# A change to a kernel

A Trainium2 kernel in raw Bass. Each change is traced through the code before it is run; then its result is given, and at the end why.

## The inputs

From the reference program:

~~~python
D_MODEL = 1024
BATCH = 1
SEQ = 256
DEPTH = 2
HEAD_DIM = 64
A_WIDTH = D_MODEL // 2
A_HEADS = A_WIDTH // HEAD_DIM
DILATED_BRANCHES = ((128, 1), (512, 4), (2048, 16))
BLOCK = 128
B_WIDTH = D_MODEL // 2
B_GROUPS = 4
B_GROUP_CH = B_WIDTH // B_GROUPS
CHUNK = 128
C_WIDTH = D_MODEL // 2
CONV_WIDTH = 31
D_WIDTH = D_MODEL // 2
D_HEADS = D_WIDTH // HEAD_DIM
N_BUCKETS = 32
MAX_DISTANCE = 2048
N_GROUPS = 4
EXPERTS_PER_GROUP = 4
N_EXPERTS = N_GROUPS * EXPERTS_PER_GROUP
EXPERT_TOP_K = 2
D_EXPERT = D_MODEL // 2
EPS = 1e-6
NEG = -1e30
N_EVEN = (DEPTH + 1) // 2
N_ODD = DEPTH // 2
DEPTH_2 = 1
GRID_W = 64
D_A = D_MODEL
A_BLOCKS = 16
A_BW = D_A // A_BLOCKS
CONV_W = 4
RG_C = 8.0
N_HEADS = 16
D_B = N_HEADS * HEAD_DIM
WIN_R = 8
WIN_C = 16
IN_SPLITS = (D_A, D_A, D_B, D_B, D_B, D_B, D_MODEL, D_MODEL)
IN_COLS = sum(IN_SPLITS)
_drawn_inputs = setup_inputs
def setup_inputs(seed=0):
    out = dict(first_inputs(seed))
    for name, value in second_inputs(seed + 1).items():
        if name != "x":
            out[name + "_2"] = value
    return out
def setup_inputs(seed=0):
    import zlib
    import numpy as np
    out = dict(_drawn_inputs(seed))
    spreads = {}
    factors = {'ev_gmlp_ln_g': 3.842,
     'ev_gmlp_ln_b': 8.0,
     'ev_b_s': 2.827,
     'od_b_dw': 7.937,
     'od_conv_ln_g': 2.678,
     'od_conv_ln_b': 8.0,
     'moe_b_group': 8.0,
     'moe_b_router': 8.0,
     'g_pre_2': 3.391,
     'b_r_f_2': 50.764,
     'b_i_f_2': 29.635,
     'b_r_b_2': 59.419,
     'b_i_b_2': 29.833,
     'rpb_2': 8.0,
     'g_final_2': 8.53,
     'conv_b_2': 4.234}
    for name, (base, spread) in spreads.items():
        noise = np.random.default_rng([zlib.crc32(name.encode()), seed]).standard_normal(out[name].shape)
        drawn = base * np.exp(spread * noise) if base else spread * noise
        out[name] = __import__('jax').numpy.asarray(drawn.astype(out[name].dtype))
    for name, factor in factors.items():
        out[name] = (out[name] * factor).astype(out[name].dtype)
    return out
~~~

## The kernel

This version passes the check below. Parts that the changes do not touch are left out, as marked.

~~~python
from contextlib import ExitStack
import numpy as np
import concourse.bass as bass
from concourse import mybir
F32 = mybir.dt.float32
BF16 = mybir.dt.bfloat16
I32 = mybir.dt.int32
ALU = mybir.AluOpType
ACT = mybir.ActivationFunctionType
AX = mybir.AxisListType.X
P = 128
D = 1024
KT = D // P
S = 256
# ... lines 15 to 91 left out
def program(nc, a, out):
    ctx = ExitStack()
    with ctx:
        named = {}
        def sem(name):
            if name not in named:
                named[name] = ctx.enter_context(nc.semaphore(name))
            return named[name]
# ... lines 100 to 119 left out
        rgc = sb("rgc", [P, 48])
# ... lines 121 to 124 left out
        ps = [ctx.enter_context(nc.psum_tensor(f"bank{n}", [P, 512], F32)) for n in range(8)]
        def at(kb, *shape):
            n = int(np.prod(shape))
            v = arena[:, int(kb * 256):int(kb * 256) + n]
            if len(shape) == 2:
                v = v.rearrange("p (a b) -> p a b", b=shape[1])
            if len(shape) == 3:
                v = v.rearrange("p (a b c) -> p a b c", b=shape[1], c=shape[2])
            return v
        xn = at(0, TT, D)
        hT = at(8, KT, S)
# ... lines 136 to 149 left out
        crs = at(56.5, S)
        e_sb, sp_sb, att_sb = at(57.5, 4, 384), at(69.5, 4, 384), at(66.5, 2, 384)
        neg_ge, neg_ones = at(82, P), at(82.5, P)
        gate_diag, logit_parts = at(44, D), at(48, S)
        rt = at(24, 1024)
        sel = rt[:, 960:980]
        is_slot = at(28, TT, 2, P)
        pick, pick_g = at(30, TT, P), at(31, TT, P)
        x_cur, g_cur, silu_g = at(56, KT, P), at(60, S), at(61, HW)
        x_squares, z_squares = at(16, TT, D), at(24, TT, D)
        hid, hidT, y_pair = at(64, HW), at(66, 4, P), at(68, D)
        o_w = [at(24, 4096), at(40, 4096), at(56, 4096)]
        o_hidT, o_silu = at(16, 4, S), at(20, 4, S)
        fn_bc = at(72, D)
        zbT = at(0, KT, S)
        xa_raw = at(36, KT, 3 + S)
        gaT = at(36, KT, S)
        xc = at(44.5, KT, S)
        gbT = at(44.5, KT, S)
        yaT = at(52.5, KT, S)
        rg_t, rg_ti, rg_root = ([at(66.5 + 2 * n + w, S) for w in range(2)] for n in range(3))
# ... lines 171 to 177 stand in the diff
        ge = kc[:, K_GE:K_GE + P]
        lt = kc[:, K_LT:K_LT + P]
        ones = kc[:, K_ONE:K_ONE + P]
        low_diag = kc[:, K_NEG:K_NEG + P]
        bias_dram = nc.dram_tensor("bias_rows_dram", (8, 384), F32, kind="Internal").ap()
        rpb_dram = nc.dram_tensor("rpb_rows_dram", (16, 7, P), F32, kind="Internal").ap()
        rpb_pad, rpb_back = at(67, 7, P), at(70.5, 7, P)
        gates_dram = nc.dram_tensor("gate_rows_dram", (3, D), F32, kind="Internal").ap()
        affine_dram = nc.dram_tensor("affine_rows_dram", (LAYERS, 2, D), F32, kind="Internal").ap()
        def by_row(v):
            return v.rearrange("p (a k) -> p k a", k=KT)
        def bc(ap, shape):
            return ap.to_broadcast(shape)
        loaded = [sem(f"ring_loaded{n}") for n in range(RING)]
        bank_full = [sem(f"bank_full{n}") for n in range(4)]
        bank_free = [sem(f"bank_free{n}") for n in range(4)]
        unit_done = sem("unit_done")
        dense = {}
        for name in ("ev0 ev1 ev2 ev4 ev3 mixA evo0 evo1 gateB "
                     "od0 od1 od2 od3 od4 odo0 odo1 gateD "
                     "in0 in1 in4 in6 in8 in2 in3 in10 in11 in12 in13 in5 in7 in9 "
# ... lines 199 to 233 left out
        beside_near = {0: "in3", 1: "in10", 2: "in11", 3: "in12", 4: "in13", 5: "in5", 6: "in7", 7: "in9",
# ... lines 235 to 249 left out
            def wait(self):
                self.eng.wait_ge(self.sem, self.n)
# ... lines 252 to 269 left out
        rows = [(0, rows_of(a["b_ada"]), 96), (96, rows_of(a["b_c_2"]), 24), (120, rows_of(a["c"]), 8)]
        place = CV_C2
        for name, n in (("c_2", 8), ("norm1_g", 16), ("norm2_g", 16), ("g_pre_2", 8), ("od_b_dw", 4),
                        ("od_conv_ln_g", 4), ("od_conv_ln_b", 4), ("conv_b_2", 8), ("b_r_f_2", 8),
                        ("b_i_f_2", 8), ("b_r_b_2", 8), ("b_i_b_2", 8), ("lam_f_2", 8), ("lam_b_2", 8)):
            rows.append((place, rows_of(a[name]), n))
            place += n
        assert place == CV_DW
        n_first = len(rows)
        for j in range(4):
            rows.append((2 * P + CONV * j, a["od_w_dw"][0, :, j * P:(j + 1) * P], CONV))
        rows.append((3 * P, rows_of(a["conv_w_2"][0]), 32))
        ready_rows = {"urgent": rows[0:3], "norms": rows[3:n_first], "taps": rows[n_first:]}
# ... lines 283 to 333 left out
        def _(pe):
# ... lines 335 to 350 left out
            def by_channel(name, rhs, halves=(0, 1), arrived=lambda k: None):
                if 0 in halves:
                    held[name] = weights()
                w = held[name]
                for b in halves:
                    k0 = bank_of(name, b)
                    for t in range(2):
                        c = (2 * b + t) * P
                        for k in range(KT):
                            if b == 0 and t == 0:
                                arrived(k)
                            mm = pe.matmul(ps[k0][:, t * S:(t + 1) * S], w[:, k, c:c + P], rhs[:, k, :],
                                           start=(k == 0), stop=(k == KT - 1))
                    mm.then_inc(unit_done if b else bank_full[k0], 1)
# ... lines 365 to 470 left out
            def turn_rows(which, blocks):
                rows_wait(pe, which)
                for n, rows in blocks:
                    mm = pe.transpose(ps[5][:, n * P:n * P + rows], stage[0:rows, n, :], ident[0:rows, 0:rows])
# ... lines 475 to 493 left out
            def scores(h):
# ... lines 495 to 499 left out
                p0 = 64 * (h % 2)
                q, k = qT[p0:p0 + 64, h // 2 % 4, :], kT[p0:p0 + 64, h // 2 % 4, :]
# ... lines 502 to 522 left out
            def stick_values(p):
                pe.wait_ge(sem("probsT_ready"), 8 + 2 * p + 2)
                bank = stick_bank(2 * p)
                outs = [bank[64 * half:64 * half + 64, 0:S] for half in range(2)]
                vs = [v_tok[:, :, 64 * (2 * p + half):64 * (2 * p + half) + 64] for half in range(2)]
                for half in range(2):
                    pe.matmul(outs[half], vs[half][:, 0, :], att_sb[:, half, 0:S], start=True, stop=True)
                for half in range(2):
                    mm = pe.matmul(outs[half][:, P:S], vs[half][:, 1, :], att_sb[:, half, S:S + P], start=False, stop=True,
# ... lines 532 to 543 left out
            def turn_near(h):
                n = 16 + h
                pe.wait_ge(sem("probs_ready"), n + 1)
                if h % 2:
                    pe.wait_ge(sem("probsT_ready"), n)
# ... lines 549 to 554 left out
            def pair_values(p):
                pe.wait_ge(sem("probsT_ready"), 16 + 2 * p + 2)
# ... lines 557 to 569 left out
            def values(n, h):
                pe.wait_ge(sem("probsT_ready"), n + 1)
# ... lines 572 to 576 left out
            def experts(layer):
# ... lines 578 to 582 left out
                for r in range(2):
                    for g in range(4):
                        state_there(2 * layer + 1)(4 * r + g)
                        mm = pe.matmul(ps[4][32 * g:32 * g + 32, 0:S], rw[:, 4 * r + g, :], hT[:, 4 * r + g, :],
# ... lines 587 to 645 left out
                def chunks(bank, lhs, k, m0, cut, n, start, stop):
                    s0 = (first + m0) % RING
                    for g in range(CHUNKS):
                        col, e = CHUNK * g, int(g >= n)
                        mm = pe.matmul(bank[col:col + CHUNK, :], lhs[:, k, col:col + CHUNK], ring[:, (s0 + e) % RING, cut],
                                       start=start, stop=stop, tile_position=(0, col))
                    return mm
                def gate_up(j, n):
                    pe.wait_ge(sem("x_cur_act"), j + (done + 1))
                    for bank, m0 in ((4, 0), (5, 2)):
                        landed(m0, j)
                        landed(m0 + 1, j)
                        for k in range(KT):
                            if bank == 4 and k == 4:
                                pe.wait_ge(sem("x_cur_dve"), j + (done + 1))
                            mm = chunks(ps[bank], x_cur, k, m0, slice(k * 512, k * 512 + 512), n,
# ... lines 662 to 694 left out
                def down(j, n):
                    pe.wait_ge(sem("hidT_ready"), j + (done + 1))
                    for half in range(2):
                        for f in range(4):
                            mm = chunks(ps[6 + half], hidT, f, 4,
                                        slice(f * D + half * 512, f * D + half * 512 + 512), n,
# ... lines 701 to 746 left out
            def late_experts(layer):
                with pe.Fori(0, LATE) as j:
                    there = pe.value_load(late[0:1, layer, 0, bass.ds(j, 1)], min_val=0, max_val=1)
                    with pe.If(there > 0):
                        for m, w in enumerate(o_w[:2]):
                            pe.wait_ge(sem(f"o_loaded{layer}{m}"), j * 16 + 16)
                            wv = w.rearrange("p (k c) -> p k c", c=512)
                            for c in range(4):
                                for k in range(KT):
                                    mm = pe.matmul(ps[2 * m + c // 2][:, (c % 2) * S:(c % 2) * S + S],
                                                   wv[:, k, c * P:(c + 1) * P], hT[:, k, :],
# ... lines 758 to 770 left out
            by_channel("ev0", hT, arrived=state_there(0))
            pe.wait_ge(sem("cv_ready"), 2)
            turn_rows("taps", ((2, 124), (3, 32)))
            by_channel("ev1", hT)
# ... lines 775 to 791 left out
            def beside_turn(h):
                if h < 2:
                    quarter_by_token("ev4", hT, 2 * h)
# ... lines 795 to 797 left out
                elif h < 5:
                    quarter_by_channel("ev3", hT, 2 * h - 6)
# ... lines 800 to 805 left out
            def beside_values(h):
                if h < 2:
                    quarter_by_token("ev4", hT, 2 * h + 1)
                elif h == 2:
                    group_main(1, (3,))
                elif h < 5:
                    if h == 3:
                        group_columns(1)
                    quarter_by_channel("ev3", hT, 2 * h - 5)
# ... lines 815 to 818 left out
            by_token("ev2", hT, first_dilated)
# ... lines 820 to 841 left out
            by_channel("od0", hT, arrived=state_there(2))
            by_channel("od1", hT)
            group_main(4)
            by_channel("od2", hT)
            group_columns(4)
            by_channel("od3", hT)
            group_main(5)
            def first_scores():
# ... lines 850 to 855 left out
                for ct in range(4):
                    mm = pe.matmul(ps[4][:, S:2 * S], ones, cacc[:, ct, :], start=(ct == 0), stop=(ct == 3))
                mm.then_inc(sem("conv_sums_full"), 1)
            by_token("od4", hT, first_scores)
# ... lines 860 to 867 left out
            for ct in range(4):
                mm = pe.matmul(ps[2][:, S:2 * S], ones, csq[:, ct, :], start=(ct == 0), stop=(ct == 3))
# ... lines 870 to 875 left out
            for part in (range(4, 8), range(4)):
                for b in range(TT):
                    k0 = bank_of("odo0", b)
                    for k in part:
                        if b == 0 and k >= 4:
                            pe.wait_ge(sem("o_taken"), 8 + 2 * (k - 3))
                        elif b == 0 and k == 0:
                            pe.wait_ge(sem("conv_ready"), 2)
                        mm = pe.matmul(ps[k0][:, :], oT[:, k, b * P:(b + 1) * P], w[:, k, :], start=(k == 4), stop=(k == 3))
                    if part[0] == 0:
                        mm.then_inc(unit_done if b else bank_full[k0], 1)
            by_token("odo1", oT, arrived=first_tile(3))
            group_main(6, (0, 1))
            turn_tile(3, 1)
            experts(1)
            state_turned(1)
            by_channel("in0", hT, arrived=state_there(4))
            by_channel("in1", hT)
            by_channel("in4", hT)
            last_columns()
            by_channel("in6", hT)
# ... lines 897 to 936 stand in the diff
                turn_near(h0)
                if p == 6:
                    pe.wait_ge(sem("ya_ready"), KT)
                by_channel(name, yaT if name.startswith("pa") else hT, (0,))
                turn_near(h1)
                if p < 7:
                    pair_scores(p + 1)
                by_channel(name, yaT if name.startswith("pa") else hT, (1,))
                if p == 4:
                    taken(pe, "in9")
                pair_values(p)
            def heads_there(k):
                if k in (0, 6, 7):
                    pe.wait_ge(sem("yb_ready"), (1, 2, 3)[(0, 6, 7).index(k)])
            def merged_there(b, k):
                if b == 0 and k % 2 == 0:
                    pe.wait_ge(sem("merged_ready"), k // 2 + 1)
            by_channel("pb0", oT, arrived=heads_there)
            by_channel("pb1", oT)
            by_token("wo0", gaT, arrived=merged_there)
            by_token("wo1", gaT)
        @block.scalar
        def _(act):
            step = Steps(act, "act_steps")
# ... lines 961 to 984 left out
            def normalise():
                root(small[:, RSTD:RSTD + 2], "ms_ready", "root_ready")
                act.wait_ge(sem("rstd_ready"), 1)
                act.activation(xn[:, 1, :], x[:, 1, :], ACT.Copy, scale=small[:, RSTD + 1:RSTD + 2])\
                   .then_inc(sem("xn_ready_act"), 1)
            def turned():
                act.wait_ge(sem("gain_ready"), 1)
                for b in (0, 2):
                    act.wait_ge(sem("turned"), b + 1)
                    for k in (2 * b, 2 * b + 1):
                        act.activation(hT[:, k, :], ps[b][:, (k % 2) * S:(k % 2 + 1) * S], ACT.Identity,
                                       bias=mod[:, k:k + 1], scale=gs[:, 0, 0, k:k + 1]).then_inc(sem("hT_act"), 1)
            def square_half(t, h, squares):
                act.activation(half_of(squares, t, h), half_of(x, t, h), ACT.Square, scale=1.0 / 32, accum_out=sq(t, h))\
                   .then_inc(sem("x_sum"), 1)
            def tile_root(t, no, last_sum):
                act.wait_ge(sem("pre_ready"), 2 * no + t + 1)
                act.activation(of_tile(ROOT, t), last_sum, ACT.Sqrt, bias=of_tile(PRE, t)).then_inc(sem("tile_root"), 1)
            def tile_out(r, t):
# ... lines 1004 to 1010 left out
                for k in range(4):
                    ins = act.activation(hT[:, k, t * P:(t + 1) * P], turned_bank(r, t, 0)[:, k * P:(k + 1) * P],
                                         ACT.Identity, bias=mod[:, sh + k:sh + k + 1], scale=gs[:, r, 0, k:k + 1])
                    if t == 1:
                        ins.then_inc(sem("hT_act"), 1)
            def second_tile(r):
# ... lines 1017 to 1022 left out
                act.activation(dst, src, ACT.Copy, scale=of_tile(INV, 1)).then_inc(sem("xn_act"), 1)
            def state_norm(r):
                no = r - 1
                for t in range(TT):
                    for h in range(2):
                        act.wait_ge(sem("x_half"), 4 * no + 2 * t + h + 1)
                        square_half(t, h, x_squares)
                        if r == 4:
                            act.wait_ge(sem("z_half"), 2 * t + h + 1)
                            act.activation(half_of(z_squares, t, h), half_of(xn, t, h), ACT.Square, scale=1.0 / 32,
# ... lines 1033 to 1048 left out
            def take(name, b, dst, func=ACT.Copy, scale=1.0):
                src, free = full_at(act, name, b)
                v = src[:, :].rearrange("p (a b) -> p a b", b=dst.shape[2]) if len(dst.shape) == 3 else src[:, :]
                act.activation(dst, v, func, scale=scale).then_inc(free, 1)
            def both(name, dst, func=ACT.Copy, scale=1.0):
                take(name, 0, dst[:, 0:2, :], func, scale)
                take(name, 1, dst[:, 2:4, :], func, scale)
# ... lines 1056 to 1059 left out
            def softmax_exp(kind):
# ... lines 1061 to 1065 left out
                for m in range(2):
# ... lines 1067 to 1069 left out
                    ins = act.activation(p[:, m * S:m * S + width[m]], p[:, m * S:m * S + width[m]], ACT.Exp,
                                         bias=small[:, c:c + 1], **kw)
# ... lines 1072 to 1074 left out
            def softplus_log(h):
# ... lines 1076 to 1079 left out
                act.activation(e_sb[:, b, :], e_sb[:, b, :], ACT.Ln, bias=1.0).then_inc(sem("log_ready"), 1)
            def stick_exp(h):
                act.wait_ge(sem("probsT_full"), 8 + h + 1)
                act.activation(att_sb[:, h % 2, :], stick_bank(h)[:, 0:384], ACT.Exp)\
                   .then_inc(sem("probsT_ready"), 1)
# ... lines 1085 to 1087 left out
            def turned_probs(n, width):
                act.wait_ge(sem("probsT_full"), n + 1)
                act.copy(prT[:, 0:width], ps[5][:, 0:width]).then_inc(sem("probsT_ready"), 1)
            def turned_near(h):
                n = 16 + h
                act.wait_ge(sem("probsT_full"), n + 1)
                act.copy(near_prT[h % 2], ps[5][:, :]).then_inc(sem("probsT_ready"), 1)
# ... lines 1095 to 1097 left out
            def head_out(n, h):
                act.wait_ge(sem("o_full"), n + 1)
                p0 = 64 * (h % 2)
                act.copy(oT[p0:p0 + 64, h // 2, :], ps[6 + n % 2][p0:p0 + 64, 0:S]).then_inc(sem("o_taken"), 1)
            def early_diagonals(name):
# ... lines 1103 to 1105 left out
                for k in range(KT):
                    ins = act.activation(gate_diag[:, k * P:(k + 1) * P], ident, ACT.Copy,
                                         scale=mod[:, c0 + k:c0 + k + 1])
# ... lines 1109 to 1112 left out
            def experts(layer):
# ... lines 1114 to 1123 left out
                def tokens_taken(j):
                    sh = (24, 72)[layer]
                    act.wait_ge(sem("gather_full"), 2 * j + (2 * done + 1))
                    for k in range(4):
                        ins = act.activation(x_cur[:, k, :], ps[6][:, k * P:(k + 1) * P], ACT.Identity,
                                             bias=mod[:, sh + k:sh + k + 1],
                                             scale=gs[:, 2 * layer + 1, 0, k:k + 1])
# ... lines 1131 to 1178 left out
            act.activation(rgt[:, 0:16], rgt[:, 0:16], ACT.Exp, scale=-1.0).then_inc(sem("setup_ready"), 1)
            take("ev0", 0, qT[:, 0:2, :], scale=0.125)
# ... lines 1181 to 1229 left out
            both("od1", glT, ACT.Tanh, 0.5)
            group_copy(4)
            act.preload_act_table_set("natural_log_exp_and_others")
            both("od2", qT, scale=0.125)
# ... lines 1234 to 1242 left out
            for p in range(4):
# ... lines 1244 to 1252 left out
                if p == 2:
# ... lines 1254 to 1256 left out
                    act.activation(crs, crs, ACT.Exp, scale=-0.5).then_inc(sem("root_ready"), 1)
            act.wait_ge(sem("conv_steps"), 3)
            for ct in range(4):
                ins = act.activation(oT[:, ct, :], cacc[:, ct, :], ACT.Silu,
                                     bias=cv[:, CV_LNB + ct:CV_LNB + ct + 1], scale=cv[:, CV_LNG + ct:CV_LNG + ct + 1])
# ... lines 1262 to 1266 left out
            act.preload_act_table(ACT.Sqrt)
            some = late_flag(1)
            state_norm(4)
            go_on(1, some)
            for t in range(TT):
                tile_out(4, t)
            root(small[:, RSTD:RSTD + 2], "ms_ready", "root_ready", 4)
            for i, name in enumerate(("in0", "in1")):
                for b in range(2):
                    c = 4 * i + 2 * b
                    take(name, b, xa_raw[:, c:c + 2, 2:2 + S])
            both("in4", qT, scale=0.125)
            both("in6", kT)
            tokens("in8", v_tok)
            def half_tanh(name, dst, signal=None):
                for b in range(2):
                    if signal is None:
                        take(name, b, dst[:, 2 * b:2 * b + 2, :], ACT.Tanh, 0.5)
                        continue
                    src, _ = full_at(act, name, b)
                    act.activation(dst[:, 2 * b:2 * b + 2, :], src[:, :].rearrange("p (a b) -> p a b", b=S),
# ... lines 1288 to 1300 stand in the diff
                step(act.activation(rg_decay[way], t, ACT.Exp, scale=rgt[:, c:c + 1], bias=rgt[:, c:c + 1]))
                step(act.activation(t, t, ACT.Tanh, scale=rgc[:, c:c + 1], bias=rgc[:, c:c + 1]))
            def recurrence_roots():
                step.wait()
                for way in range(2):
                    act.activation(rg_root[way], rg_t[way], ACT.Sqrt).then_inc(sem("rg_root_ready"), 1)
            def evict(name):
                if name in ("in2", "in3"):
                    i = int(name[2:]) - 2
                    half_tanh(name, yaT[:, 4 * i:4 * i + 4, :], "z_tanh")
                if name in ("in10", "in11"):
                    i = int(name[2:]) - 10
                    half_tanh(name, zbT[:, 4 * i:4 * i + 4, :], "z_tanh")
                if name in ("in12", "in13"):
                    i = int(name[2:]) - 12
                    half_tanh(name, gaT[:, 4 * i:4 * i + 4, :])
                if name == "in5":
                    act.wait_ge(sem("scores_full"), 16 + 8)
                    both("in5", qT, scale=0.125)
                if name == "in7":
                    both("in7", kT)
                if name == "in9":
                    act.wait_ge(sem("o_full"), 16 + 8)
                    tokens("in9", v_tok)
                if name in ("in14", "in15"):
                    act.wait_ge(sem("ya_ready"), KT)
                    i = int(name[2:]) - 14
                    half_tanh(name, gbT[:, 4 * i:4 * i + 4, :])
            act.wait_ge(sem("rgc_ready"), 1)
            head[0] = 16
            for half in range(2):
                softmax_exp("near")
            for p in range(8):
# ... lines 1334 to 1357 stand in the diff
            act.preload_act_table(ACT.Sqrt)
            no = 4
            for n, (t, h) in enumerate(((0, 0), (1, 0), (0, 1))):
                act.wait_ge(sem("x_half"), 4 * no + n + 1)
                square_half(t, h, x_squares)
            act.wait_ge(sem("x_sum"), 4 * no + 3)
            tile_root(0, no, sq(0, 1))
            act.wait_ge(sem("x_half"), 4 * no + 4)
            square_half(1, 1, x_squares)
            act.wait_ge(sem("x_sum"), 4 * no + 4)
            tile_root(1, no, sq(1, 1))
            act.wait_ge(sem("tile_inv"), 2 * no + 2)
            act.activation(xg[:, 0:512], xg[:, 0:512], ACT.Copy, scale=of_tile(INV, 1)).then_inc(sem("out_1_act"), 1)
            act.wait_ge(sem("out_1_act"), 1)
            act.dma_start(out.rearrange("b (t p) d -> p (b t) d", p=P)[:, 1, 0:512], xg[:, 0:512])\
               .then_inc(sem("out_sent"), 16)
        @block.vector
        def _(dve):
            step = Steps(dve, "dve_steps")
            def stt(out_, in0, scalar, in1, op0, op1):
                return dve.scalar_tensor_tensor(out_, in0, scalar, in1, op0, op1)
# ... lines 1379 to 1395 left out
            def turned():
                dve.wait_ge(sem("gain_ready"), 1)
                for b in (1, 3):
                    dve.wait_ge(sem("turned"), b + 1)
                    for k in (2 * b, 2 * b + 1):
                        dve.tensor_scalar(hT[:, k, :], ps[b][:, (k % 2) * S:(k % 2 + 1) * S],
                                          gs[:, 0, 0, k:k + 1], mod[:, k:k + 1], ALU.mult, ALU.add)\
                           .then_inc(sem("hT_dve"), 1)
            def tile_out(r, t):
# ... lines 1405 to 1411 left out
                for k in range(4, 8):
                    ins = dve.tensor_scalar(hT[:, k, t * P:(t + 1) * P],
# ... lines 1414 to 1509 left out
            def modulate(n):
# ... lines 1511 to 1514 left out
                for k in (2 * (n % 4), 2 * (n % 4) + 1):
                    scale = c_rep[:, 0, k, 0:1]
                    if k == 0:
                        ins = dve.tensor_scalar(part, w[:, 0, :], scale, None, ALU.mult)
                    else:
# ... lines 1520 to 1523 left out
                        ins = stt(part, w[:, k % 2, :], scale, part, ALU.mult, ALU.add)
# ... lines 1525 to 1527 left out
            def modulate_short(n):
# ... lines 1529 to 1532 left out
                for k in range(KT):
                    scale = c_rep[:, 1, k, 0:1]
                    if k == 0:
                        ins = dve.tensor_scalar(part, w[:, 0, :], scale, None, ALU.mult)
                    else:
                        step.wait()
                        ins = stt(part, w[:, k, :], scale, part, ALU.mult, ALU.add)
# ... lines 1540 to 1553 left out
            def take(name, b, dst, scale=1.0):
                src, free = full_at(dve, name, b)
                v = src[:, :].rearrange("p (a b) -> p a b", b=dst.shape[2]) if len(dst.shape) == 3 else src[:, :]
                dve.tensor_scalar(dst, v, scale, None, ALU.mult).then_inc(free, 1)
            def add_mixed(name, half, b, tmp):
                n, cols_ = dense[name], slice(half * 512, half * 512 + 512)
# ... lines 1560 to 1566 left out
            def score_max(kind, ahead=0):
# ... lines 1568 to 1574 left out
                def backwards(v, rows, n):
                    return bass.AP(v.tensor, v.offset + n - 1, [list(v.ap[0]), [n, rows], [-1, n]])
                def by_row(v, n):
                    return v.rearrange("p (r n) -> p r n", n=n)
                if kind == "dilated":
                    both = ((slice(0, S), S, backwards(bias_a[:, h, :], 1, S)),
                            (slice(S, S + P), P, backwards(bias_a[:, h, 0:P], 1, P)))
                else:
                    nb = bias_n[:, (h // 2) % 2, h % 2, :]
                    both = ((slice(0, S), GRID, backwards(nb[:, 2 * GRID:], 4, GRID)),
                            (slice(S, 2 * S), GRID, backwards(nb, 4, GRID)))
                for m, (cut, n_row, bias) in enumerate(both):
                    step(ttr(by_row(p[:, cut], n_row), by_row(bank[:, cut], n_row), bias, ALU.add, ALU.max, -3e38,
# ... lines 1588 to 1591 left out
            def score_probs(kind):
# ... lines 1593 to 1596 left out
                cuts = (slice(0, S), slice(S, S + P) if kind == "dilated" else slice(S, 2 * S))
# ... lines 1598 to 1761 left out
            def experts(layer):
# ... lines 1763 to 1768 left out
                def of_pair(v, j):
                    cols_ = slice(2 * j, 2 * j + 2) if isinstance(j, int) else bass.ds(2 * j, 2)
# ... lines 1771 to 1821 left out
            def late_experts(layer):
                with dve.Fori(0, LATE) as j:
                    there = dve.value_load(late[0:1, layer, 0, bass.ds(j, 1)], min_val=0, max_val=1)
                    with dve.If(there > 0):
# ... lines 1826 to 1837 left out
                        for t in range(TT):
                            for half in range(2):
                                cut = slice(half * 512, half * 512 + 512)
                                stt(ada_part[:, :], ps[4 + 2 * t + half][:, :], small[:, 50 + t:51 + t],
                                    gate_bc[:, cut], ALU.mult, ALU.mult).then_inc(sem(f"o_steps{layer}"), 1)
                                dve.wait_ge(sem(f"o_steps{layer}"), j * 10 + (n + 1))
                                ins = dve.tensor_tensor(x[:, t, cut], x[:, t, cut], ada_part[:, :], ALU.add)
# ... lines 1845 to 1868 left out
            e, s_, s2 = rgt[:, 0:16], at(86, 16), at(86.25, 16)
            two_sp = rgc[:, 0:16]
            dve.wait_ge(sem("setup_ready"), 3)
            step(dve.tensor_scalar(s_, e, 2.0, None, ALU.add))
            step.wait()
            step(dve.reciprocal(s_, s_))
            step.wait()
            step(dve.tensor_tensor(s_, s_, e, ALU.mult))
            step.wait()
            step(dve.tensor_tensor(s2, s_, s_, ALU.mult))
# ... lines 1879 to 1886 left out
            step(stt(two_sp, two_sp, 4.0, s_, ALU.mult, ALU.mult))
# ... lines 1888 to 1893 left out
            dve.tensor_scalar(rgc[:, 16:48], cv[:, CV_RF:CV_RF + 32], 0.5, None, ALU.mult)\
# ... lines 1895 to 1999 left out
            def taps(two, lo, hi):
                for j in range(lo, hi):
                    for ct in (two, two + 1):
                        w = cv[:, CV_DW + CONV * ct + j:CV_DW + CONV * ct + j + 1]
                        if j == 0:
                            ins = dve.tensor_scalar(cacc[:, ct, :], hcT[:, ct, 0:S], w,
                                                    cv[:, CV_BDW + ct:CV_BDW + ct + 1], ALU.mult, ALU.add)
                        else:
                            dve.wait_ge(step.sem, step.n - (1 if j > lo else 0))
                            ins = stt(cacc[:, ct, :], hcT[:, ct, j:j + S], w, cacc[:, ct, :], ALU.mult, ALU.add)
# ... lines 2010 to 2066 left out
            for j in range(4):
                for ct in range(KT):
                    w = cv[:, CV_CW2 + 8 * j + ct:CV_CW2 + 8 * j + ct + 1]
                    if j == 0:
                        ins = dve.tensor_scalar(xc[:, ct, :], xa_raw[:, ct, 0:S], w,
                                                cv[:, CV_CB2 + ct:CV_CB2 + ct + 1], ALU.mult, ALU.add)
                    else:
                        if ct == 0:
                            step.wait()
                        ins = stt(xc[:, ct, :], xa_raw[:, ct, j:j + S], w, xc[:, ct, :], ALU.mult, ALU.add)
                    if j < 3 or ct < KT - 1:
                        step(ins)
            ins.then_inc(sem("xc_ready"), 1)
# ... lines 2080 to 2086 left out
            def recurrence(ct, way):
                n = 2 * ct + way
                t_i, root, u, h_f, h_b, decay = rg_ti[way], rg_root[way], rg_u, rg_hf, rg_hb, rg_decay[way]
                dve.wait_ge(sem("rg_root_ready"), n + 1)
                step(stt(t_i, t_i, 1.0, xc[:, ct, :], ALU.add, ALU.mult))
                step(stt(root, decay, 1.0, root, ALU.add, ALU.mult))
                step.wait()
                dve.tensor_tensor(u, root, t_i, ALU.mult).then_inc(sem("rg_u_ready"), 1)
                dve.wait_ge(sem("rg_u_ready"), n + 1)
                def way_of(v):
                    if way == 0:
                        return v
                    return bass.AP(v.tensor, v.offset + S - 1, [list(v.ap[0]), [-1, S]])
                dve.tensor_tensor_scan(way_of(h_b if way else h_f), way_of(decay), way_of(u), 0.0,
                                       ALU.mult, ALU.add).then_inc(sem("rg_scanned"), 1)
                dve.wait_ge(sem("rg_scanned"), n + 1)
                if way:
                    taken(dve, "in2" if ct < 4 else "in3")
                    step(dve.tensor_tensor(h_f, h_f, h_b, ALU.add))
                    step.wait()
                    stt(yaT[:, ct, :], h_f, 0.25, yaT[:, ct, :], ALU.mult, ALU.mult).then_inc(sem("ya_ready"), 1)
# ... lines 2108 to 2119 left out
            def scan_pair(ct):
                recurrence(ct, 0)
                recurrence(ct, 1)
            def gated(name, i, g, last):
                for b in range(2):
                    src, free = full_at(dve, name, b)
                    v = src[:, :].rearrange("p (a b) -> p a b", b=S)
                    gv_ = g[:, 4 * i + 2 * b:4 * i + 2 * b + 2, :]
                    stt(gv_, gv_, 1.0, v, ALU.add, ALU.mult).then_inc(free, 1)
                    if last:
                        n = dense[name]
                        dve.wait_ge(bank_free[2 * (n % 2) + b], n // 2 + 1)
                        m = gaT[:, 4 * i + 2 * b:4 * i + 2 * b + 2, :]
                        dve.tensor_tensor(m, m, gv_, ALU.add).then_inc(sem("merged_ready"), 1)
            def times_gate(lo, hi):
                dve.wait_ge(sem("o_taken"), 16 + 2 * hi)
                stt(oT[:, lo:hi, :], oT[:, lo:hi, :], 0.5, zbT[:, lo:hi, :], ALU.mult, ALU.mult)\
                   .then_inc(sem("yb_ready"), 1)
            def silus(i, dst, first):
                for b in range(2):
                    silu(f"in{i}", b, dst[:, first % 8 + 2 * b:first % 8 + 2 * b + 2, :], first // 2 + b)
            near_pair(0)
            for p in range(8):
                if 1 <= p <= 4:
# ... lines 2144 to 2153 stand in the diff
                taken(dve, f"in{12 + i}")
            gated("pa0", 0, gaT, False)
            for i in range(2):
                taken(dve, f"in{10 + i}")
            times_gate(0, 6)
            times_gate(6, 7)
            gated("pa1", 1, gaT, False)
            times_gate(7, 8)
            taken(dve, "pa1")
            for i in range(2):
                taken(dve, f"in{14 + i}")
                gated(f"pb{i}", i, gbT, True)
            dve.wait_ge(sem("gate_rows_loaded"), 48)
            step.wait()
            no, tmp = 4, (pr[:, 0, :], pr[:, 1, :])
            def times_gain(h):
                dve.wait_ge(sem("x_half"), 4 * no + 2 + 2 * h)
                return dve.tensor_tensor(xg[:, h * 512:h * 512 + 512], half_of(x, 1, h), gf_bc[:, h * 512:h * 512 + 512],
                                         ALU.mult)
            for b in range(TT):
                add_mixed("wo0", 0, b, tmp)
            for t in range(TT):
# ... lines 2176 to 2190 left out
        def _(pool):
            step = Steps(pool, "pool_steps")
            sent = Steps(pool, "pool_sent", 16)
            def load_router(layer):
                with nc.allow_non_contiguous_dma(reason="rows of four logits"):
# ... lines 2196 to 2247 left out
                    expert = pool.value_load(which, min_val=0, max_val=EXPERTS - 1)
                    for m, w in enumerate((a["moe_w_gate"], a["moe_w_up"], a["moe_w_down"])):
                        order = "e (k p) c -> p (e k) c" if m == 2 else "e (p k) c -> p (e k) c"
                        src = w[layer][bass.ds(expert, 1)].rearrange(order, p=P)
                        pool.dma_start(o_w[m].rearrange("p (k c) -> p k c", c=src.shape[2]), src)\
                            .then_inc(sem(f"o_loaded{layer}{m}"), 16)
                there = pool.value_load(late[0:1, layer, 0, 0:1], min_val=0, max_val=1)
                with pool.If(there > 0):
                    load(0)
                with pool.Fori(1, LATE) as j:
                    there = pool.value_load(late[0:1, layer, 0, bass.ds(j, 1)], min_val=0, max_val=1)
                    with pool.If(there > 0):
                        pool.wait_ge(sem(f"o_y_taken{layer}"), j)
                        load(j)
            def load_bias(pair):
                with nc.allow_non_contiguous_dma(reason="one row per query"):
                    for half, h in ((0, 0), (0, 1), (1, 0), (1, 1)):
                        src = bass.AP(rpb_dram.tensor, (2 * pair + h) * 7 * P + (1 - half) * P + 1,
                                      [[1, GRID], [P, 6], [1, GRID]])
                        dst = bias_n[64 * half:64 * half + 64, pair % 2, h, :].rearrange("p (i c) -> p i c", c=GRID)
                        pool.dma_start(dst, src).then_inc(sem(f"bias_n_loaded{pair % 2}"), 16)
# ... lines 2269 to 2277 stand in the diff
            pool.wait_ge(sem("ada_ready"), 12)
            step(pool.memset(rpb_pad[0:16, :, :], 0.0))
            step.wait()
            with nc.allow_non_contiguous_dma(reason="short rows"):
                sent(pool.dma_start(rpb_pad[0:16, :, 48:79], a["rpb_2"][0, :, 4:11, :]))
            sent.wait()
            turned_row = bass.AP(rpb_pad.tensor, rpb_pad.offset + P - 1, [[rpb_pad.ap[0][0], 16], [P, 7], [-1, P]])
            step(pool.tensor_copy(rpb_back[0:16, :, :], turned_row))
            step.wait()
            pool.dma_start(rpb_dram, rpb_back[0:16, :, :]).then_inc(sem("rpb_sent"), 16)
            pool.wait_ge(sem("rpb_sent"), 16)
            pool.wait_ge(sem("rb_used"), 1)
            load_router(1)
# ... lines 2291 to 2303 stand in the diff
                if h % 2 == 0:
                    pool.wait_ge(sem("max_ready"), 8 + h + 2)
                    load_bias(h // 2 + 2)
# ... lines 2307 to 2312 stand in the diff
        "moe_w_down", "final_norm_g", "c_2", "g_pre_2", "w_c_2", "b_c_2", "w_in_2", "conv_w_2", "conv_b_2",
        "w_r_f_2", "b_r_f_2", "w_i_f_2", "b_i_f_2", "lam_f_2", "w_r_b_2", "b_r_b_2", "w_i_b_2", "b_i_b_2",
        "lam_b_2", "rpb_2", "w_pa_2", "w_pb_2", "w_o_2", "g_final_2"]
def kernel(**inputs):
    import concourse.bacc as bacc
    from concourse.bass_utils import run_bass_kernel_spmd
    nc = bacc.Bacc("TRN2", target_bir_lowering=False, num_devices=1)
    main, early, onehot = tables()
    arrays = {name: np.ascontiguousarray(inputs[name]) for name in _INS}
    arrays |= {"k_main": main, "k_early": early, "k_onehot": onehot}
    sent, aps = {}, {}
    for name, v in arrays.items():
        sent[f"in_{name}"] = v
        aps[name] = nc.dram_tensor(f"in_{name}", v.shape, mybir.dt.from_np(v.dtype), kind="ExternalInput").ap()
    out = nc.dram_tensor("out_0", (1, S, D), F32, kind="ExternalOutput").ap()
    program(nc, aps, out)
    r = run_bass_kernel_spmd(nc, [sent], core_ids=[0])
    return r.results[0]["out_0"]
~~~

## The check

Each version is built for the chip and then run in the instruction-level simulator with its race detector on. The run must end, and the outputs must be finite and agree with the reference within bounds. A version can fail by a data race, a semaphore race, a deadlock, NaN or inf, wrong values, a read of memory that it has not written, or a refusal by the build. The simulator fills memory that was never written with NaN and refuses most reads of bytes that still belong to an earlier tile. The race detector takes semaphore waits and drains, with what follows from them, as order. Queue order serves between TensorE's matmuls and transposes, except in the row-tile case below; on another engine it does not order a compute instruction's write after an earlier compute instruction's read, whatever the distance. It also counts as data races, when nothing orders them, two engines on one PSUM bank and 32-partition quadrant, reads included; two matmuls from different row tiles of one tiling mode into one bank and quadrant; and two Pool instructions in which different Q7 cores both read or both write the same 16 partitions, the cores being counted from each operand's start partition. A wait on an engine's compute instruction covers its earlier compute instructions. Most reads of SBUF or PSUM bytes last written under another tensor's name are refused, padding included.

## Change 1, to the kernel above

~~~diff
--- before.py
+++ after.py
@@ -171,7 +171,8 @@
         rg_u, rg_hf, rg_hb = (at(kb, S) for kb in (72.5, 73.5, 74.5))
         rg_decay = [at(82 + w, S) for w in range(2)]
         bias_n = at(76, 2, 2, 6 * GRID)
-        rg_w = at(84, 2, 4, P)
+        rg_w = at(84, 2, 4, 64)
+        xc_turned = at(86, 2, S)
         gf_bc = at(24, D)
         xg = at(28, D)
         ident = kc[:, K_ID:K_ID + P]
@@ -897,40 +898,50 @@
             by_token("in8", hT)
             for name in ("in4", "in6", "in8"):
                 taken(pe, name)
-            def recurrence_gates(ct, way):
-                n = 2 * ct + way
-                if n:
-                    pe.wait_ge(sem("rg_gates_taken"), n)
+            def recurrence_gates(ct):
+                buf = ct % 2
+                if ct:
+                    pe.wait_ge(sem("rg_gates_taken"), 2 * ct)
                 else:
                     pe.wait_ge(sem("xc_ready"), 1)
-                pe.wait_ge(sem(f"rg_w_loaded{ct % 2}"), 16 * 8 * (ct // 2 + 1))
-                for g in range(2):
-                    mm = pe.matmul(ps[4][:, g * S:(g + 1) * S], rg_w[:, ct % 2, 2 * way + g, :], xc[:, ct, :],
-                                   start=True, stop=True)
-                mm.then_inc(sem("rg_gates_full"), 1)
+                pe.wait_ge(sem("probsT_ready"), 16 + ct + 1)
+                pe.wait_ge(sem(f"rg_w_loaded{buf}"), 16 * 8 * (ct // 2 + 1))
+                pe.wait_ge(sem(f"xc_turned_loaded{buf}"), 16 * 2 * (ct // 2 + 1))
+                low, high = slice(0, 64), slice(64, P)
+                for way in range(2):
+                    cols = slice(way * S, way * S + S)
+                    for rows, outs in ((low, low), (high, high)):
+                        pe.matmul(ps[4][outs, cols], rg_w[rows, buf, 2 * way, :], xc[rows, ct, :],
+                                  start=True, stop=True)
+                    for rows, outs in ((high, low), (low, high)):
+                        mm = pe.matmul(ps[5][outs, cols], rg_w[rows, buf, 2 * way + 1, :], xc_turned[rows, buf, :],
+                                       start=True, stop=True)
+                        if outs == high:
+                            mm.then_inc(sem("rg_gates_full"), 1)
             def second_scores():
                 for name in ("in5", "in7"):
                     taken(pe, name)
                 pair_scores(4)
-                recurrence_gates(7, 0)
+                recurrence_gates(7)
             pair_scores(0)
             by_channel("in2", hT)
             for p in range(4):
                 h0, h1 = 2 * p, 2 * p + 1
                 turn_near(h0)
-                recurrence_gates(h0, 0)
-                by_channel(beside_near[h0], hT)
+                by_channel(beside_near[h0], hT, (0,))
+                recurrence_gates(h0)
+                by_channel(beside_near[h0], hT, (1,))
+                pe.wait_ge(sem("rg_gates_taken"), 2 * h0 + 2)
                 turn_near(h1)
-                recurrence_gates(h0, 1)
                 if p < 3:
                     pair_scores(p + 1)
                     by_channel(beside_near[h1], hT, (0,))
-                    recurrence_gates(h1, 0)
+                    recurrence_gates(h1)
                     by_channel(beside_near[h1], hT, (1,))
                 else:
                     by_token("in9", hT, second_scores)
+                pe.wait_ge(sem("rg_gates_taken"), 2 * h1 + 2)
                 pair_values(p)
-                recurrence_gates(h1, 1)
             for p in range(4, 8):
                 h0, h1 = 2 * p, 2 * p + 1
                 name = beside_near[h0]
@@ -1288,13 +1299,13 @@
                                    ACT.Tanh, scale=0.5).then_inc(sem(signal), 1)
             def recurrence(ct, way):
                 n = 2 * ct + way
-                act.wait_ge(sem("rg_gates_full"), n + 1)
+                act.wait_ge(sem("rg_gates_full"), 2 * ct + 2)
                 if ct:
                     act.wait_ge(sem("rg_scanned"), n - 1)
                 t, t_i = rg_t[way], rg_ti[way]
                 hr, hi = 16 + 16 * way + ct, 24 + 16 * way + ct
-                step(act.activation(t, ps[4][:, 0:S], ACT.Tanh, scale=0.5, bias=rgc[:, hr:hr + 1]))
-                act.activation(t_i, ps[4][:, S:2 * S], ACT.Tanh, scale=0.5, bias=rgc[:, hi:hi + 1])\
+                step(act.activation(t, ps[4][:, way * S:way * S + S], ACT.Tanh, scale=0.5, bias=rgc[:, hr:hr + 1]))
+                act.activation(t_i, ps[5][:, way * S:way * S + S], ACT.Tanh, scale=0.5, bias=rgc[:, hi:hi + 1])\
                    .then_inc(sem("rg_gates_taken"), 1)
                 step.wait()
                 c = 8 * way + ct
@@ -1334,24 +1345,27 @@
                 h0, h1 = 2 * p, 2 * p + 1
                 turned_near(h0)
                 if p < 4:
-                    recurrence(h0, 0)
                     evict(beside_near[h0 - 1] if p else "in2")
+                    for way in range(2):
+                        recurrence(h0, way)
+                    recurrence_roots()
                 turned_near(h1)
                 if p < 4:
-                    recurrence(h0, 1)
+                    evict(beside_near[h0])
+                if p == 3:
+                    for way in range(2):
+                        recurrence(h1, way)
                     recurrence_roots()
-                    evict(beside_near[h0])
                 if p < 7:
                     for m in range(2):
                         softmax_exp("near")
-                if p < 4:
-                    recurrence(h1, 0)
+                if p < 3:
+                    for way in range(2):
+                        recurrence(h1, way)
+                    recurrence_roots()
                 if p in (5, 6):
                     evict(beside_near[h0 - 2])
                 pair_out(p)
-                if p < 4:
-                    recurrence(h1, 1)
-                    recurrence_roots()
                 if p == 3:
                     evict("in9")
             act.dma_start(gf_bc, a["g_final_2"].partition_broadcast(P)).then_inc(sem("last_gains_loaded"), 16)
@@ -2144,10 +2158,10 @@
                     scan_pair(2 * p - 1)
                 if p < 2:
                     silus((2, 10)[p], (yaT, zbT)[p], 8 * p)
+                if p < 4:
+                    scan_pair(2 * p)
                 if p < 7:
                     near_pair(p + 1)
-                if p < 4:
-                    scan_pair(2 * p)
                 if p < 2:
                     silus((3, 11)[p], (yaT, zbT)[p], 8 * p + 4)
             for i in range(2):
@@ -2269,9 +2283,13 @@
             def load_gates(ct):
                 for s_, name in enumerate(("w_r_f_2", "w_i_f_2", "w_r_b_2", "w_i_b_2")):
                     for half in range(2):
-                        cut = slice(64 * half, 64 * half + 64)
-                        pool.dma_start(rg_w[cut, ct % 2, s_, cut], a[name][0, 2 * ct + half])\
+                        p0 = 64 * (half if s_ % 2 == 0 else 1 - half)
+                        pool.dma_start(rg_w[p0:p0 + 64, ct % 2, s_, :], a[name][0, 2 * ct + half])\
                             .then_inc(sem(f"rg_w_loaded{ct % 2}"), 16)
+            def turn_channels(ct):
+                for p0 in (0, 64):
+                    pool.dma_start(xc_turned[p0:p0 + 64, ct % 2, :], xc[64 - p0:P - p0, ct, :])\
+                        .then_inc(sem(f"xc_turned_loaded{ct % 2}"), 16)
             pool.wait_ge(sem("ada_ready"), 8)
             broadcast_gate(0, mod[:, 16:24])
             affine_by_row(0)
@@ -2291,13 +2309,14 @@
             overflow(0)
             pool.wait_ge(sem("ada_ready"), 20)
             broadcast_gate(1, mod[:, 64:72])
-            step(pool.memset(rg_w[:, :, :, :], 0.0))
-            step.wait()
             for n in range(2):
                 load_bias(n)
                 load_gates(n)
             affine_by_row(1)
             overflow(1)
+            pool.wait_ge(sem("xc_ready"), 1)
+            for n in range(2):
+                turn_channels(n)
             pool.wait_ge(sem("half_gate_ready"), 1)
             broadcast_gate(2, half_gate[:, :])
             for h in range(12):
@@ -2307,6 +2326,7 @@
                 if h < KT - 2:
                     pool.wait_ge(sem("rg_gates_full"), 2 * h + 2)
                     load_gates(h + 2)
+                    turn_channels(h + 2)
 _INS = ["x", "c", "rel_bias", "norm1_g", "norm2_g", "w_ada", "b_ada", "ev_w_in", "ev_w_out", "ev_gmlp_ln_g",
         "ev_gmlp_ln_b", "ev_w_s", "ev_b_s", "od_w_in", "od_w_out", "od_w_dw", "od_b_dw", "od_conv_ln_g",
         "od_conv_ln_b", "moe_w_group", "moe_b_group", "moe_w_router", "moe_b_router", "moe_w_gate", "moe_w_up",
~~~

### Trace

1. Hunks in order.
 - Layout: `rg_w` becomes `at(84, 2, 4, 64)` and `xc_turned = at(86, 2, S)` is new.
 - PE: `recurrence_gates(ct)` does both ways, with 64-row matmuls into `ps[4]` and `ps[5]`. New waits are on `probsT_ready`, `xc_turned_loaded{buf}` and `rg_gates_taken`. The `beside_near[h0]` product is split in halves.
 - ACT `recurrence`: waits `rg_gates_full` 2ct+2; reads `ps[4]` for r and `ps[5]` for i at columns way*S.
 - ACT loop: evictions and recurrences are reordered.
 - DVE: `scan_pair(2 * p)` moves before `near_pair(p + 1)`.
 - Pool: gate weights are placed by half, `turn_channels` is added, the memset is dropped, and a `xc_ready` wait comes before `broadcast_gate(2)`.

2. Layout. `rg_w` is 2*4*64 = 512 floats, 84 to 86. `xc_turned` is 512 floats, 86 to 88. Together they are exactly the old `rg_w` range. `rg_decay` ends at 84. The DVE temporaries `s_` and `s2` at 86 belong to setup. The first `xc_turned` write follows `xc_ready`, a later DVE instruction, so it follows them.

3. Values. For r (`s_` 0, 2), half 0 sits on partitions 0-63 and meets `xc[low]`, output low; half 1 goes high to high. For i (`s_` 1, 3), `p0 = 64 * (1 - half)` puts half 0 on 64-127. `turn_channels` with p0=64 copies `xc[0:64]` there, and `(high, low)` gives output low, the channels of half 0. With p0=0 it copies `xc[64:128]`, and `(low, high)` gives output high. Indices 2*way and 2*way+1 match r_f, i_f, r_b, i_b. Each contraction is one 64-block, so the zeros that the memset supplied are no longer read. ACT reads r from `ps[4]` and i from `ps[5]`, biases unchanged. Values agree.

4. Do row tiles collide? In `ps[4]`, output quadrants 0-1 always come from row tile 0 and quadrants 2-3 from row tile 64. In `ps[5]`, quadrants 0-1 come from row tile 64 and quadrants 2-3 from row tile 0. Both ways keep that, so no bank and quadrant gets two row tiles. Each output is 256 fp32 columns inside one bank. Each matmul is a whole group with `start=True`; way 1 clears way 0's bits but, as the Trainium skill's PSUM page says, not the data, and nothing accumulates later. Stationary and moving operands start on the same partition, 0 or 64, both legal tile starts. Tile positions are not passed here, nor in the first matmul of `stick_values`, whose outputs start at 0 and 64; `scores` slices rows at 0 and 64. Legal operands.

5. Is `ps[5]` shared safely with the transposes? `turn_near(0)` writes it; gates(0) waits `probsT_ready` 17, set by ACT's copy out of `ps[5]`. Before `turn_near(1)` PE waits `rg_gates_taken` 2, whose second increment is on the way-1 read of `ps[5]`. Gates(1) waits 18. Before `pair_values(0)`, and so before `turn_near(2)`, PE waits 4. Middle, h=5: gates(5) waits 22, then taken 12 before `turn_near(6)`. Last: gates(7) waits 24, then taken 16 before `turn_near(8)`. For `ps[4]`, gates(ct) waits taken 2ct, and the increment covers the earlier activation. Closed.

6. `rg_gates_full` rises once per way, on the `(low, high)` matmul: two per ct. ACT waits 2ct+2, the final one. The tensor engine page states that matmuls complete in program order, so the increment covers both banks. No matmul runs in either bank while ACT reads.

7. DMA counts. Per ct, `rg_w_loaded` gets 8*16 and `xc_turned_loaded` gets 2*16. Waits for ct=0, 2, 6 are 128, 256, 512 and 32, 64, 128, full totals each time. The refill for ct=h+2 follows `rg_gates_full` 2h+2, so buffer h%2 has been read and the earlier wait passed. No wait can be met by the wrong increment. The SBUF-to-SBUF copy keeps the partition in dim 0, and `at` gives both sides one dtype.

8. Could the `xc` read by DMA race with `gbT` over the same bytes? The last copy, ct=7, is waited by PE, then `rg_gates_full`, ACT, `rg_root_ready`, DVE, `ya_ready` 8, and only then is `in14` evicted. Ordered. The first copies follow `xc_ready`, on the final convolution step.

9. Deadlock, p=0. PE: `turn_near(0)`, in3 half 0, gates(0), in3 half 1, taken 2. ACT: `turned_near(0)`, evict in2, recurrence(0), roots. DVE: silus(2), which needs only the in2 tanh, then `scan_pair(0)`, then `near_pair(1)`. PE goes on to `turn_near(1)`, `pair_scores(1)`, in10 half 0 on the in2 banks freed by silus(2), then gates(1) needing `turned_near(1)`. ACT: evict in3, exps for pair 1 (scores are issued, DVE is past scan 0), recurrence(1) with `rg_scanned` 1 and 2, then `pair_out(0)` after PE passes taken 4. It runs.

10. p=1. DVE `scan_pair(1)` has roots(1). ACT evicts in10 before recurrence(2), so silus(10) is fed. Recurrence(2) wants `rg_scanned` 3, from scan_pair(1). Then `scan_pair(2)`, `near_pair(2)`. Recurrence(3) comes after the pair 2 exps and wants `rg_scanned` 5, given by scan_pair(2), now ahead of `near_pair(2)`. in12 takes the banks freed by silus(10); in11 took in3's, freed by silus(3) at the end of DVE's p=0.
 p=2: in13 takes in11's banks after silus(11); ACT evicts in12 before recurrence(4) and in13 before recurrence(5), so in5 and in7 get banks. Recurrence(5) wants 9, from scan_pair(4).

11. p=3. ACT: `turned_near(6)`, evict in5 (`scores_full` 24, satisfied by `pair_scores(3)` at p=2), recurrence(6) wanting 11 from `scan_pair(5)`, `turned_near(7)`, evict in7. PE's `second_scores` waits in5 and in7 taken, both already ahead on ACT, then scores pair 4 and issues gates(7). ACT recurrence(7) wants `rg_scanned` 13 from `scan_pair(6)`, which DVE does before `near_pair(4)`. Then the exps, PE's taken 16, `pair_values(3)`, `pair_out(3)`, evict in9. No cycle. Where `by_token` calls the callback is left out, but nothing there depends on a later ACT step.

12. Pool. The `xc_ready` wait stands after `overflow(1)`, and `xc` needs nothing later from Pool. `load_gates(2)` needs `max_ready` 10 and full 2, met in p=0; h=4 needs 14, from `near_pair(2)`, before gates(6). The delayed `broadcast_gate(2)` feeds `gate_rows_loaded` 48, needed near the end. The removed `step.wait()` ordered the memset; the `ada_ready` 20 wait that guarded the region remains. Earlier users of 84 to 86 are in lines left out.

13. ACT scratch reuse: way w of n overwrites `rg_t`, `rg_ti` and `rg_decay` after `rg_scanned` n-1, the scan of n-2. `rg_root` is rewritten later still. For n=14 that is 13, correct.

14. The riskiest access is the gate write into `ps[5]` between transposes, closed by `pe.wait_ge(sem("probsT_ready"), 16 + ct + 1)` and the `rg_gates_taken` waits. The engine orders close on every trip followed. What remains is in unprinted lines. The forecast is a pass.

Verdict before the run: it passes the check (chance of passing: 86 in 100).

### Result

The version passed the check. It also gave the right result on a Trainium2 chip.

## Why change 1 passed

A near version failed with a data race:

~~~text
PsumBankConflict: PSUM bank conflict (core 0): Activation READ(bank4) and the earlier PE WRITE(bank4) both use PSUM bank 4, partitions 0-31, and nothing orders them: the earlier instruction is PE instruction #3002 and engine Activation is only synchronized with PE instructions through #3001.
Prior Instruction I-2793 :  PE Matmult out=[dt.float32@bank4_set+256:[[512, 64], [1, 256]]] in=[dt.float32@arena_set+11392:[[22528, 64], [1, 256]], dt.float32@arena_set+21632:[[22528, 64], [1, 64]]] start_tensor_calc=True stop_tensor_calc=True tile_size=(64, 64) tile_position=(0, 0) 
[cut]
~~~

From that version to this one:

~~~diff
--- before.py
+++ after.py
@@ -1300,5 +1300,5 @@
             def recurrence(ct, way):
                 n = 2 * ct + way
-                act.wait_ge(sem("rg_gates_full"), n + 1)
+                act.wait_ge(sem("rg_gates_full"), 2 * ct + 2)
                 if ct:
                     act.wait_ge(sem("rg_scanned"), n - 1)
~~~

The riskiest place is the first read of `ps[4]`. `recurrence_gates(ct)` now issues both ways in one run: way 0 fills columns 0 to 255 of `ps[4]` and `ps[5]`, then way 1 writes columns 256 to 511 of the same banks. `rg_gates_full` rises once per way, so way 0's increment arrives while way 1's matmuls may still be writing. The passing line `act.wait_ge(sem("rg_gates_full"), 2 * ct + 2)` holds both of ACT's reads back until way 1's last matmul.

The near version waited for `n + 1`, which for way 0 is `2 * ct + 1`. Its message shows this pair. The write is to `bank4_set+256`, the way-1 half. Its moving operand at 11392 is `xc` for ct 0 (44.5 * 256). Its weights at 21632 lie 128 floats past 84 * 256 = 21504, which is slot 2 of buffer 0, the way-1 r weights. ACT was ordered only through #3001, and the write is #3002.

Disjoint columns do not help. The check's rule, and the Trainium skill's PSUM page, count two engines per bank and 32-partition quadrant.

Later, `rg_gates_taken` keeps the next gates and transposes off both banks, and the `probsT_ready` wait keeps gates off `ps[5]` until its transpose has been copied out.

The trace in hindsight. Step 6 decided it: the wait for the second increment means that "No matmul runs in either bank while ACT reads", exactly what the near run lacked. Step 5 closed the reverse direction and the transposes in `ps[5]`. The recount of 512-float buffers, waits 128, 256, 512 and 32, 64, 128, and `rg_scanned` 3, 5, 9, 11, 13 agrees with the code. Step 12's earlier users of 84 to 86 and step 11's place of the `by_token` callback rested on left-out lines; the pass settles both for the check, and the run on the chip gave the right result. The trace did not say that way 0's read would collide under a per-way count.

To carry over. When a change issues two matmul groups into one PSUM bank and 32-partition quadrant back to back with an increment after each, check that the first reader of that quadrant on another engine waits for the last group's increment, even if it reads only the first group's columns.
